# A change to a kernel

A Trainium2 kernel in raw Bass. Each change is traced through the code before it is run; then its result is given, and at the end why.

## The inputs

From the reference program:

~~~python
D_MODEL = 1024
BATCH = 1
SEQ = 512
DEPTH = 2
PLE_DIM = 256
HEAD_DIM = 64
N_Q_HEADS = 16
N_KV_HEADS = 4
Q_PER_KV = N_Q_HEADS // N_KV_HEADS
WINDOW = 128
BLOCK = 128
ROPE_THETA = 10000.0
ATT_Q = N_Q_HEADS * HEAD_DIM
ATT_KV = N_KV_HEADS * HEAD_DIM
RW_HEADS = 16
RW_HEAD = 64
RW_DIM = RW_HEADS * RW_HEAD
DECAY_RANK = 64
ICLR_RANK = 64
GATE_RANK = 160
RW_SHIFT_COLS = 3 * RW_DIM + DECAY_RANK + ICLR_RANK + GATE_RANK
D_IN = ATT_Q + 2 * ATT_KV + RW_SHIFT_COLS + 2 * D_MODEL
FFN_DIM = 2816
CONV_W = 3
NORM_EPS = 1e-6
GN_EPS = 64e-5
POOL_WINDOWS = (2, 4, 8, 16)
N_POOL_GROUPS = len(POOL_WINDOWS)
POOL_GROUP_DIM = D_MODEL // 8
POOL_DIM = N_POOL_GROUPS * POOL_GROUP_DIM
N_HEADS = D_MODEL // 128
QK_NOPE = 64
QK_ROPE = 32
V_DIM = 64
Q_LORA = 384
KV_LORA = 256
ATTN_DIM = N_HEADS * V_DIM
Q_BLOCK = 128
D_FF = 4 * D_MODEL
N_MOD = 6
EPS = 1e-6
IN_SPLITS = (POOL_DIM, Q_LORA, KV_LORA, QK_ROPE, D_MODEL, D_MODEL)
D_IN_2 = sum(IN_SPLITS)
def setup_inputs(seed=0):
    out = dict(first_inputs(seed))
    for name, value in second_inputs(seed + 1).items():
        if name != "x":
            out[name + "_2"] = value
    return out
def setup_inputs(seed=0):
    import zlib
    import numpy as np
    out = dict(_drawn_inputs(seed))
    spreads = {}
    factors = {'att_sinks': 4.512,
     'rw_gn_b': 5.179,
     'conv_b': 4.865,
     'ln1_g_2': 8.0,
     'ln2_g_2': 8.0,
     'b_ada_2': 6.409,
     'q_norm_g_2': 8.0,
     'w_uq_2': 5.505,
     'kv_norm_g_2': 8.0,
     'w_uk_2': 6.332,
     'pool_scale_2': 8.0,
     'final_g_2': 2.828}
    for name, (base, spread) in spreads.items():
        noise = np.random.default_rng([zlib.crc32(name.encode()), seed]).standard_normal(out[name].shape)
        drawn = base * np.exp(spread * noise) if base else spread * noise
        out[name] = __import__('jax').numpy.asarray(drawn.astype(out[name].dtype))
    for name, factor in factors.items():
        out[name] = (out[name] * factor).astype(out[name].dtype)
    return out
~~~

## The kernel

This version passes the check below. Parts that the changes do not touch are left out, as marked.

~~~python
from contextlib import ExitStack
import numpy as np
import concourse.bass as bass
from concourse import mybir
F32 = mybir.dt.float32
F32R = mybir.dt.float32r
I32 = mybir.dt.int32
BF16 = mybir.dt.bfloat16
ACT = mybir.ActivationFunctionType
ALU = mybir.AluOpType
AX = mybir.AxisListType
ADD, SUB, MUL, MAX = ALU.add, ALU.subtract, ALU.mult, ALU.max
P = 128
TOK = 512
BLK = 4
D = 1024
KD = D // P
LAYERS = 2
UNIT = 1024
RAW = 2
SLOTS = 3
# ... lines 22 to 25 left out
ADA, ADA_LAG, SUM_LAG = 2, 3, 4
ADA_W, ADA_K = 512, 2
# ... lines 28 to 44 left out
QT, KVT = 3, 2
FT2 = 4 * D // P
MODS = 48
# ... lines 48 to 71 left out
        self.at = {n: i + 1 for i, n in enumerate(names)}
# ... lines 73 to 79 left out
    return dict(zip(names, made)), sorted(m.num for m in made)
# ... lines 81 to 88 left out
def norm_square_act(act, s, b, name, i, src):
    if i >= 2:
        act.wait_ge(s[name + "_ss"], i - 1)
    act.activation(b["sq"][:, i % 2], src, ACT.Square).then_inc(s[name + "_sq"], 1)
def table_act(act, b, name, func):
    at = WARM.index(name)
    act.activation(b["warm"][:, at:at + 1], b["c"]("eps6"), func)
def norm_root_act(act, s, b, name, n, dim):
    rt = b["rtn" if name == "nx" else "rt"]
    act.wait_ge(s[name + "_ss"], n)
    act.activation(rt[:], b["ps"][:, b["norm_bank"], 0:BLK], ACT.Sqrt, scale=1.0 / dim, bias=b["c"]("eps6")) \
        .then_inc(s[name + "_rt"], 1)
def norm_act(act, s, b, name, src, n, dim, ready=None):
    for i in range(n):
        if ready:
            act.wait_ge(*ready(i))
        norm_square_act(act, s, b, name, i, src(i))
    norm_root_act(act, s, b, name, n, dim)
# ... lines 107 to 122 left out
def norm_sum_pe(pe, s, b, name, i, n):
    pe.wait_ge(s[name + "_sq"], i + 1)
    column_sums(pe, b, b["sq"][:, i % 2], i == 0, i == n - 1).then_inc(s[name + "_ss"], 1)
# ... lines 126 to 130 left out
        last = column_sums(pe, b, b["sq"][:, i % 2], False, i == KD - 1)
    last.then_inc(s[name + "_ss"], 1)
def norm_spread_pe(pe, s, b, name):
    if name != "n1":
        pe.wait_ge(s[name + "_rs"], 1)
    rt = b["rtn" if name == "n1" else "rt"]
    for c in range(BLK):
        last = pe.transpose(b["rstd"][:, c * P:(c + 1) * P], rt[:, c:c + 1].broadcast_to([P, P]), b["c"]("ident"))
    last.then_inc(s[name + "_sp"], 1)
def norm_pe(pe, s, b, name, n):
    for i in range(n):
        norm_sum_pe(pe, s, b, name, i, n)
    norm_spread_pe(pe, s, b, name)
def norm_dve(dve, s, name, b):
    dve.wait_ge(s[name + "_rt"], 1)
    dve.reciprocal(b["rt"][:], b["rt"][:]).then_inc(s[name + "_rs"], 1)
    dve.wait_ge(s[name + "_sp"], 1)
# ... lines 148 to 150 left out
def split_matmuls(pe, ps, left, right, n, start=True, stop=True):
    last = None
    for k in range(n):
        for i, (a, c) in enumerate(((0, 0), (0, 1), (1, 0))):
            last = pe.matmul(ps, left[a](k), right[c](k), start=start and k == 0 and i == 0,
                             stop=stop and k == n - 1 and i == 2)
    return last
def tiles_of(high, low):
    return (lambda k: high[:, k]), (lambda k: low[:, k])
def columns_of(unit, n, at=0, width=P, j=0, m=P):
    def part(x):
        w = x[:, at:at + n * width].rearrange("p (k n) -> p k n", k=n)
        return lambda k: w[:, k, j:j + m]
    return part(unit[0]), part(unit[1])
# ... lines 165 to 168 left out
class Ring:
    def __init__(self, s, b):
        self.s, self.b, self.u = s, b, 0
    def take(self, pe):
        slot = weight_slot(self.b, self.u)
# ... lines 174 to 177 left out
class HighParts:
    def __init__(self, s, b, freed):
        self.s, self.b, self.freed, self.u = s, b, freed, LEAD
    def upto(self, act, n):
        while self.u < min(n, len(self.freed) + self.b["leads"]):
            u = self.u
            act.wait_ge(self.s[f"w_in{u % RAW}"], 16 * (u // RAW))
            if u >= SLOTS:
                act.wait_ge(*self.freed[u - SLOTS])
            act.activation(self.b["Whi"][:, weight_slot(self.b, u)], self.b["raw"][:, raw_slot(self.b, u)], ACT.Copy).then_inc(self.s["w_hi"], 1)
            self.u += 1
    def around(self, act, u):
        self.upto(act, u + SLOTS)
def low_parts(pool, s, b, first, end, pieces=1):
    for u in range(max(first, LEAD), end):
        pool.wait_ge(s["w_hi"], u - LEAD + 1)
        slot = weight_slot(b, u)
# ... lines 195 to 198 left out
def stream_loads(sp, s, b, first, end, beside=None):
    for u in range(first, end):
        if u >= RAW + LEAD:
            sp.wait_ge(s["w_lo"], u - RAW - LEAD + 1)
        units, total = b["units"], b["units"].shape[0]
# ... lines 204 to 212 left out
def mods_dve(dve, s, b, m):
    g, kp = m // ADA_N, m % ADA_N
    sums, made = b["ps"][:, MOD_BANK], b["macc"][:, g % 2]
    w = b["ada"][:, m % ADA].rearrange("p (k n) -> p k n", k=ADA_K)
    dve.wait_ge(s[f"ada_in{m % ADA}"], 16 * (m // ADA + 1))
    if kp == ADA_N - 1 and g >= 2:
        dve.wait_ge(s["m_p"], 4 * (g - 1))
    for i in range(ADA_K):
        col = b["cact"][:, ADA_K * kp + i:ADA_K * kp + i + 1]
        if kp == 0 and i == 0:
            if m:
                dve.wait_ge(s["md_v"], ADA_K * m)
            dve.tensor_scalar(sums, w[:, i], col, None, MUL).then_inc(s["md_v"], 1)
        else:
            dve.wait_ge(s["md_v"], ADA_K * m + i)
            last = kp == ADA_N - 1 and i == ADA_K - 1
            dve.scalar_tensor_tensor(out=made if last else sums, in0=w[:, i], scalar=col, in1=sums, op0=MUL, op1=ADD) \
                .then_inc(s["md_v"], 1)
# ... lines 231 to 238 left out
def split_act(act, s, name, b, high, n, shift=None, extra=None):
    for i in range(n):
        if extra:
            extra(i)
        act.wait_ge(s[name + "_t"], i + 1)
        if shift:
            act.activation(high[:, i], b["t2"][:, i % 2], ACT.Identity, bias=shift(i)).then_inc(s[name + "_hi"], 1)
        else:
            act.activation(high[:, i], b["t2"][:, i % 2], ACT.Copy).then_inc(s[name + "_hi"], 1)
def split_dve(dve, s, name, b, make, high, low, n, shift=None):
    def tile(i):
        if i >= 2:
            dve.wait_ge(s[name + "_lo"], i - 1)
        make(i, b["t2"][:, i % 2]).then_inc(s[name + "_t"], 1)
    tile(0)
    for i in range(n):
        if i + 1 < n:
            tile(i + 1)
        dve.wait_ge(s[name + "_t"], i + 1)
        dve.wait_ge(s[name + "_hi"], i + 1)
        if shift:
            dve.scalar_tensor_tensor(out=low[:, i], in0=b["t2"][:, i % 2], scalar=shift(i), in1=high[:, i].bitcast(F32),
                                     op0=ADD, op1=SUB).then_inc(s[name + "_lo"], 1)
        else:
            dve.tensor_tensor(low[:, i], b["t2"][:, i % 2], high[:, i].bitcast(F32), SUB) \
                .then_inc(s[name + "_lo"], 1)
def scaled(dve, b, src, gain):
    return lambda i, dst: dve.scalar_tensor_tensor(out=dst, in0=src[:, i], scalar=gain(i), in1=b["rstd"][:], op0=MUL, op1=MUL)
# ... lines 267 to 273 left out
def angle_steps(dve, s, b, name, freq, names):
    tab = b["tab_" + name]
    ang, pos, turn, red = tab[:, 0], tab[:, 1].bitcast(I32), tab[:, 2], tab[:, 3]
    step = s[name + "_step"]
    for x in names:
        at = ANGLE(0, x)
# ... lines 280 to 294 left out
        elif x[0] in "bc":
# ... lines 296 to 307 left out
PREP_V = Steps("c0", "c1", "c2", "c3", "kkr", "cx", "big", "rn", "kk", "b", "na", "nr", "kf", "ks", "rk",
# ... lines 309 to 327 left out
POST_V = Steps("d", "rr", "rw", "yn", "ya", "o", "og", "yh", "yl")
# ... lines 329 to 340 left out
def shared_order():
# ... lines 342 to 363 left out
    banks, before, last = {}, {}, {}
# ... lines 365 to 367 left out
        elif key in START_BANK:
# ... lines 369 to 375 left out
        banks[key], before[key] = bank, last.get(bank)
        last[bank] = key
# ... lines 378 to 415 left out
    high, low = columns_of(ring.held, KD)
    at = n * part
    last = split_matmuls(pe, rwkv_bank(b, "g", p, x), (lambda k: high(at + k), lambda k: low(at + k)),
                         tiles_of(b["hh"][:, at:at + n], b["hl"][:, at:at + n]), n, start=part == 0, stop=part == parts - 1)
# ... lines 420 to 426 left out
    high, low = columns_of(ring.held, KD)
    at = n * part
    last = split_matmuls(pe, rwkv_bank(b, "q", i), (lambda k: high(at + k), lambda k: low(at + k)),
                         tiles_of(b["hh"][:, at:at + n], b["hl"][:, at:at + n]), n, start=part == 0, stop=part == parts - 1)
# ... lines 431 to 435 left out
def rwkv_lora_pe(pe, s, b, ring, p):
# ... lines 437 to 439 left out
    banks = [claim(pe, s, b, "g", p, y) for y in "wa"]
# ... lines 441 to 446 left out
    ps = claim(pe, s, b, "g", p, "g")
    if p:
        pe.wait_ge(s["front_a"], FRONT_A(p - 1, "trV"))
    split_matmuls(pe, ps, columns_of(w, 2, at=2 * P), tiles_of(b["loh"][:, 1:3], b["lol"][:, 1:3]), 2).then_inc(s["gemm_p"], 1)
# ... lines 451 to 458 left out
        last = pe.transpose(ps[:, c * P:(c + 1) * P], wide[:, c * P:(c + 1) * P], b["c"]("ident"))
# ... lines 460 to 465 left out
    ps = claim(pe, s, b, "ssq", p)
# ... lines 467 to 469 left out
    ps = claim(pe, s, b, "rn", p)
    pe.wait_ge(s["prep_v"], PREP_V(p, "rn"))
    head_spread(pe, ps, b["sqk"], b).then_inc(s["ssq_p"], 1)
def rwkv_turn_pe(pe, s, b, p, x):
    q = p % 2
    src, step = {"trA": (b["ar"][:, q, :, 0], "na"), "trB": (b["bh"], "bh"), "trK": (b["kh"], "kh"), "trV": (b["v"][:, q], "v")}[x]
# ... lines 476 to 493 left out
    ps = b["ps"][:, TR_BANK[x]]
    for c in range(BLK):
        blk = src[:, c] if x == "trA" else src[:, c * P:(c + 1) * P]
        last = pe.transpose(ps[:, c * P:(c + 1) * P], blk, b["c"]("ident"))
# ... lines 498 to 645 left out
    ps = claim(pe, s, b, "post", p, x)
    if x == "mean":
        pe.wait_ge(s["tail_v"], TAIL_V(p, "Y"))
        last = pe.matmul(ps, b["c"]("bd"), b["y"][:], start=True, stop=True)
    elif x == "var":
        pe.wait_ge(s["post_a"], POST_A(p, "sq"))
        last = head_sums(pe, ps, b["ysq"], b)
    else:
        pe.wait_ge(s["post_v"], POST_V(p, "rw"))
        last = head_spread(pe, ps, b["ysq"], b)
# ... lines 656 to 665 left out
        elif x in "wa":
# ... lines 667 to 699 left out
    ps = b["ps"][:, TR_BANK[x]]
# ... lines 701 to 769 left out
def rwkv_mix_dve(dve, s, b, p, names="rkv"):
    dst = {"r": b["r"][:], "k": b["k"][:], "v": b["v"][:, p % 2]}
    for x in names:
        j = "rkv".index(x)
        step = b["dz"][:, 2 if p == 0 and x == "r" else j]
# ... lines 775 to 795 left out
def rwkv_prep1_dve(dve, s, b, p):
    done = lambda x: dve.wait_ge(s["prep_v"], PREP_V(p, x))
# ... lines 798 to 802 left out
def rwkv_rn_dve(dve, s, b, p):
    done = lambda x: dve.wait_ge(s["prep_v"], PREP_V(p, x))
# ... lines 805 to 808 left out
def rwkv_prep2_dve(dve, s, b, p):
    done = lambda x: dve.wait_ge(s["prep_v"], PREP_V(p, x))
# ... lines 811 to 835 left out
def rwkv_prep3_dve(dve, s, b, p):
    done = lambda x: dve.wait_ge(s["prep_v"], PREP_V(p, x))
# ... lines 838 to 933 left out
def rwkv_out_dve(dve, s, b, p, names):
    done = lambda x: dve.wait_ge(s["post_v"], POST_V(p, x))
    ps = rwkv_bank(b, "post", p, "rr")
# ... lines 937 to 962 left out
def rwkv_pe(pe, s, b, ring):
    pair = [ring.take(pe) for _ in range(2)]
# ... lines 965 to 979 left out
    for p in range(PAIRS):
# ... lines 981 to 986 left out
        def amid(l):
# ... lines 988 to 1086 left out
def rwkv_dve(dve, s, b):
    def mixed(i):
        dve.wait_ge(s["lo_z"], i + 1)
        dve.tensor_tensor(b["dz"][:, i], b["zp"][:, i, 0:TOK], b["zp"][:, i, 1:TOK + 1], SUB).then_inc(s["lo_d"], 1)
# ... lines 1091 to 1093 left out
    def low(i):
        dve.wait_ge(s["lo_hi"], i + 1)
        dve.tensor_tensor(b["lol"][:, i], b["lo"][:, i], b["loh"][:, i].bitcast(F32), SUB).then_inc(s["lo_lo"], 1)
# ... lines 1097 to 1199 left out
def attention_pe(pe, s, b, ring):
    h = tiles_of(b["hh"], b["hl"])
# ... lines 1202 to 1206 left out
    for i in range(QEARLY, 10):
# ... lines 1208 to 1212 left out
        split_matmuls(pe, b["ps"][:, i % 4], columns_of(w, KD), h, KD).then_inc(s["qkv_p"], 1)
# ... lines 1214 to 1275 left out
def attention_act(act, s, b, high):
    for i in range(QEARLY, 10):
# ... lines 1278 to 1284 left out
        act.activation(b["zr"][:, i % 2], b["ps"][:, i % 4], ACT.Identity, scale=HD ** -0.5 if i < 8 else 1.0).then_inc(s["q_z"], 1)
# ... lines 1286 to 1288 left out
    for t in range(BLK):
        act.wait_ge(s["qkv_p"], 15 + t)
        act.activation(b["vtok"][:, t], b["ps"][:, t, 0:256], ACT.Copy).then_inc(s["v_z"], 1)
# ... lines 1292 to 1303 left out
    def out_high(m):
        act.wait_ge(s["pv_p"], 2 * m + 2)
        act.activation(b["aoh"][:, m], b["ps"][:, 6 + m % 2], ACT.Copy).then_inc(s["ao_hi"], 1)
    exps(0, 0)
    exps(0, 1)
    for m in range(PAIRS):
        for nn in range(2):
# ... lines 1311 to 1318 left out
            if nn:
                act.activation(b["PT"][:, 2], ps, ACT.Copy).then_inc(s["pt_a"], 1)
            else:
                act.activation(b["PT"][:, 0, 1:4:2], ps[:, 1:4:2], ACT.Copy).then_inc(s["pt_a"], 1)
    out_high(PAIRS - 1)
def attention_dve(dve, s, b):
# ... lines 1325 to 1346 left out
    def denominators(m):
# ... lines 1348 to 1350 left out
        dve.reciprocal(b["rd"][:, m], b["rd"][:, m]).then_inc(s["normp_v"], 1)
    def out_low(m):
        dve.wait_ge(s["ao_hi"], m + 1)
        dve.tensor_tensor(b["aol"][:, m], b["ps"][:, 6 + m % 2], b["aoh"][:, m].bitcast(F32), SUB).then_inc(s["ao_lo"], 1)
# ... lines 1355 to 1389 left out
def gated_pe(pe, s, b, ring, sources):
    for t in range(4):
        for i, (src, ready) in enumerate(sources):
            if t == 0 and ready:
                pe.wait_ge(*ready)
            for j in range(2):
# ... lines 1396 to 1399 left out
                split_matmuls(pe, b["ps"][:, 2 * i + j], columns_of(w, KD), src, KD).then_inc(s["gate_p"], 1)
def mixed_high_act(act, s, b, first, end):
    act.wait_ge(s["gate_p"], 8 * 3 + 4)
    for i in range(first, end):
        act.wait_ge(s["gate_v"], MIX_V(i // 2, f"m{i % 2}"))
        act.activation(b["hh"][:, i], b["mixed"][:, i], ACT.Copy).then_inc(s["mx_hi"], 1)
def mixed_low_dve(dve, s, b, first, end):
    for i in range(first, end):
        dve.wait_ge(s["mx_hi"], i + 1)
        dve.tensor_tensor(b["hl"][:, i], b["mixed"][:, i], b["hh"][:, i].bitcast(F32), SUB).then_inc(s["mx_lo"], 1)
def gated_act(act, s, b, high, unit, units, extra=None, amid=None):
    for t in range(4):
        if extra:
            extra(t)
        for i in range(4):
            if amid:
                amid(t, i)
# ... lines 1417 to 1423 left out
        for i in range(4, units):
            high.around(act, unit(t, i))
    mixed_high_act(act, s, b, KD - 2, KD)
def gated_dve(dve, s, b, out, extra=None):
    for t in range(4):
# ... lines 1429 to 1433 left out
            dve.wait_ge(s["gate_p"], 8 * t + 5 + i)
            dve.wait_ge(s["gate_a"], 4 * t + i + 1)
            dve.tensor_tensor(b["sg"][:, i], b["sg"][:, i], b["ps"][:, 4 + i], MUL).then_inc(s["gate_v"], 1)
        dve.wait_ge(s["gate_v"], MIX_V(t, "b1"))
# ... lines 1438 to 1445 stand in the diff
def split_pair(pe, ready, banks, units, b, done):
    for k in range(KD):
        pe.wait_ge(ready, k + 1)
        for ps, w in zip(banks, units):
            last = split_matmuls(pe, ps, columns_of(w, 1, at=k * P), tiles_of(b["hh"][:, k:k + 1], b["hl"][:, k:k + 1]), 1,
# ... lines 1451 to 1456 stand in the diff
            pair = [ring.take(pe) for _ in range(2)]
            split_pair(pe, ready, [b["ps"][:, i] for i in range(2)], pair, b, done)
        elif m >= 2:
            w = ring.take(pe)
# ... lines 1461 to 1464 left out
            split_product(pe, b["ps"][:, m % 4], w, b).then_inc(done, 1)
    summed_squares_pe(pe, s, b, name)
def copy_act(act, b, mm, copied, dst, high, first, after, n=8, func=ACT.Copy):
    for m in range(n):
        high.around(act, first + m)
# ... lines 1470 to 1476 stand in the diff
        dve.scalar_tensor_tensor(out=b["t2"][:, i % 2], in0=y[:, i], scalar=gain(i), in1=b["rstd"][:], op0=MUL, op1=MUL) \
# ... lines 1478 to 1483 stand in the diff
UP_A = Steps("ca", "cb")
UP_V = Steps("a1", "a2", "b1", "b2")
def ffn_order(tiles, part_units):
    order, at = [], []
# ... lines 1488 to 1502 left out
    return order, dict(zip(order, at)), u
# ... lines 1504 to 1508 left out
def down_pe(pe, s, b, ring, part, m, tiles):
# ... lines 1510 to 1512 left out
    if m == 0:
        pe.wait_ge(s["g_lo"], g + n)
    i = KD * part + m
    if tiles == FT and i < PAIRED:
        if i >= 2:
            pe.wait_ge(s["dn_v"], i - 1)
    elif i >= 3:
        pe.wait_ge(s["dn_v"], i - 2)
    right = [lambda k, x=x: x[:, (g + k) % GRING] for x in (b["gh"], b["gl"])]
    split_matmuls(pe, b["ps"][:, down_bank(i, tiles)], columns_of(w, n), right, n).then_inc(s["dn_p"], 1)
# ... lines 1523 to 1525 left out
def ffn_pe(pe, s, b, ring):
    for at, key in enumerate(FFN1[0]):
        if 0 <= at - SUM_LAG < MODS and (at - SUM_LAG) % ADA_N == ADA_N - 1:
            mods_pe(pe, s, b, (at - SUM_LAG) // ADA_N)
        if key[0] == "up":
            i, j = key[1:]
# ... lines 1532 to 1543 stand in the diff
            down_pe(pe, s, b, ring, key[1], key[2], FT)
            if key[2] == KD - 1:
                summed_squares_pe(pe, s, b, "n4")
        elif key[2] == 0:
            pe.wait_ge(s["mods_v"], 1)
            last_down_pe(pe, s, b, ring, FT)
def last_down_pe(pe, s, b, ring, tiles):
# ... lines 1551 to 1554 left out
    for first, end in ((0, early), (early, n)):
        pe.wait_ge(s["g_lo"], g + end)
        right = [lambda k, x=x: x[:, (g + first + k) % GRING] for x in (b["gh"], b["gl"])]
        for m in range(OPEN):
            i = KD * (parts - 1) + m
            if first == 0:
                held.append(ring.take(pe))
                pe.wait_ge(s["dn_v"], i - 2)
            left = [lambda k, x=x: x(first + k) for x in columns_of(held[m], n)]
            last = split_matmuls(pe, b["ps"][:, down_bank(i, tiles)], left, right, end - first, start=first == 0, stop=end == n)
            if end == n:
                last.then_inc(s["dn_p"], 1)
def ffn_act(act, s, b, high, first):
    def gelu(i):
        act.wait_ge(s["up_v"], UP_V(i, "a2"))
        act.activation(b["ps"][:, 2 * (i % 2)], b["acc"][:, 2 * (i % 2)], ACT.Gelu_apprx_tanh).then_inc(s["up_ge"], 1)
    def g_high(i):
        act.wait_ge(s["up_g"], i + 1)
        if i >= GRING:
            act.wait_ge(s["dn_p"], KD * ((i - GRING) // PART + 1))
        act.activation(b["gh"][:, i % GRING], b["ps"][:, 2 * (i % 2)], ACT.Copy).then_inc(s["g_hi"], 1)
    for key in FFN1[0]:
        high.around(act, first + FFN1[1][key])
        if key[0] == "up":
            i, j = key[1:]
# ... lines 1580 to 1592 stand in the diff
                g_high(i)
        elif key[1] == PARTS1 - 1:
            for m in (key[2] - 1,) if key[2] < KD - 1 else range(key[2] - 1, KD):
                if m >= 0:
                    act.wait_ge(s["dn_v"], KD * (PARTS1 - 1) + m + 1)
                    summed_square_act(act, s, b, "n4", m, b["yT"][:, m])
def down_dve(dve, s, b, part, m):
    i = KD * part + m
    dve.wait_ge(s["dn_p"], i + 1)
    ps = b["ps"][:, down_bank(i, FT)]
    if part == 0:
        dve.tensor_copy(b["yT"][:, m], ps).then_inc(s["dn_v"], 1)
    else:
        dve.tensor_tensor(b["yT"][:, m], b["yT"][:, m], ps, ADD).then_inc(s["dn_v"], 1)
def ffn_dve(dve, s, b):
    def product(i):
        dve.wait_ge(s["up_ge"], i + 1)
        dve.wait_ge(s["up_v"], UP_V(i, "b2"))
        bank = b["ps"][:, 2 * (i % 2)]
        dve.tensor_tensor(bank, bank, b["acc"][:, 2 * (i % 2) + 1], MUL).then_inc(s["up_g"], 1)
    def g_low(i):
        dve.wait_ge(s["g_hi"], i + 1)
        dve.tensor_tensor(b["gl"][:, i % GRING], b["ps"][:, 2 * (i % 2)], b["gh"][:, i % GRING].bitcast(F32), SUB).then_inc(s["g_lo"], 1)
    for at, key in enumerate(FFN1[0]):
        if at == MODS + SUM_LAG + 1:
            dve.wait_ge(s["m_p"], MODS)
            dve.tensor_copy(b["mods"][:, b["layer"]], b["ps"][:, b["norm_bank"], 0:MODS]).then_inc(s["mods_v"], 1)
        if key[0] == "down":
            down_dve(dve, s, b, key[1], key[2])
            if key[1] == PARTS1 - 1:
                square_sum_dve(dve, s, b, "n4", key[2] - 2)
            if at < MODS:
                mods_dve(dve, s, b, at)
# ... lines 1626 to 1645 stand in the diff
    out = [(s["lo_mm"], i + 1) for i in range(3)]
    for p in range(PAIRS):
        out += [(s["gemm_p"], GEMM(p, x)) for x in ("rkgv" if p else "krgv")]
    out += [(s["qkv_p"], i + 1) for i in range(10)] + [(s["qkv_p"], 14), (s["qkv_p"], 18)]
    out += [(s["gate_p"], i + 1) for i in range(32)]
    out += [(s["wo_p"], i + 1) for i in range(KD)]
    for key in FFN1[0]:
        out.append((s["up_p"], 2 * key[1] + key[2] + 1) if key[0] == "up" else (s["dn_p"], KD * key[1] + key[2] + 1))
    out += [(s["e_p"], 4), (s["e_p"], 8)] + [(s["pg_p"], i + 1) for i in range(KD)]
# ... lines 1655 to 1657 left out
AT_WO = AT_GATE + 32
AT_FFN = AT_WO + KD
AT_E = AT_FFN + FFN1[2]
AT_PG = AT_E + 2
UNITS1 = AT_PG + KD
def enter_layer(b, layer, units, next_units):
    b["layer"], b["units"], b["next_units"] = layer, units, next_units
    b["leads"] = LEAD if next_units is not None else 0
def leave_layer(b):
    total = b["units"].shape[0]
    b["slot0"], b["raw0"] = (b["slot0"] + total) % SLOTS, (b["raw0"] + total) % RAW
def first_block(nc, b, stream, stream_after, ple, ada, positions):
    names = ["tb2" + x for x in TABLE_SEMS] + ["tab_out", "n1_sp"] + \
# ... lines 1671 to 1677 stand in the diff
        def sb(into, name, *shape, dt=F32):
            b[name] = into.enter_context(nc.sbuf_tensor(name, [P, *shape], dt))
        sb(ctx, "hh", KD, TOK, dt=F32R)
        sb(ctx, "hl", KD, TOK, dt=F32R)
        b["p"] = lambda name, i: b["par"][:, b["layer"], PAR1[name] + i:PAR1[name] + i + 1]
        with ExitStack() as c:
            rwkv_buffers(c, nc, b)
        with ExitStack() as c:
            for name, *shape in (("t1", 2, TOK), ("t2", 2, TOK), ("sq", 2, TOK), ("sacc", TOK)):
                sb(c, name, *shape)
            with ExitStack() as c2:
                for name in ("aoh", "aol"):
                    sb(c2, name, KD, TOK, dt=F32R)
                with ExitStack() as c3:
                    for name, *shape in (("qk", 10, TOK), ("vtok", BLK, 256), ("zr", 2, TOK), ("sm", 3, 8, 256),
                                         ("PT", BLK, 4, P), ("top", PAIRS, 8, 3), ("parts", PAIRS, 8, 2), ("rd", PAIRS, 8)):
                        sb(c3, name, *shape)
# ... lines 1695 to 1700 left out
                    sb(c3, "sg", 4, TOK)
                    sb(c3, "tab_tb2", 4, TOK)
            with ExitStack() as c2:
                sb(c2, "yT", KD, TOK)
# ... lines 1705 to 1711 stand in the diff
                    sb(c3, "ph", 2, TOK, dt=F32R)
                    sb(c3, "pl", 2, TOK, dt=F32R)
                    sb(c3, "eT", KD, TOK)
        freed = freed_units1(s)
        assert len(freed) == UNITS1
        ffn_done = (s["dn_p"], KD * PARTS1)
        for layer in range(LAYERS):
            enter_layer(b, layer, stream[layer], stream[layer + 1] if layer + 1 < LAYERS else stream_after[0])
            with nc.Block() as block:
                @block.sync
                def _(sp):
                    sp.dma_start(b["park_x"], b["xT"][:]).then_inc(s["x_out"], 16)
# ... lines 1724 to 1726 left out
                    sp.dma_start(b["xT"][:], b["park_x"]).then_inc(s["x_back"], 16)
# ... lines 1728 to 1750 left out
                def _(pool):
# ... lines 1752 to 1761 left out
                    pool.wait_ge(s["p_hi"], 1)
                    pool.tensor_tensor(b["pl"][:], b["pT"][:], b["ph"][:].bitcast(F32), SUB).then_inc(s["p_lo"], 1)
                    low_parts(pool, s, b, AT_PG, AT_PG + 1)
                    for i in range(KD):
# ... lines 1766 to 1768 left out
                        pool.tensor_tensor(b["hl"][:, i], b["xT"][:, i], b["hh"][:, i].bitcast(F32), SUB).then_inc(s["h3_lo"], 1)
                    low_parts(pool, s, b, AT_PG + 2, UNITS1 + b["leads"])
                @block.tensor
                def _(pe):
                    ring = Ring(s, b)
                    h = tiles_of(b["hh"], b["hl"])
                    norm_spread_pe(pe, s, b, "n1")
                    rwkv_pe(pe, s, b, ring)
                    pe.wait_ge(s["post_a"], POST_A(PAIRS - 1, "sd"))
                    attention_pe(pe, s, b, ring)
                    gated_pe(pe, s, b, ring, ((h, None), (h, None), (tiles_of(b["aoh"], b["aol"]), (s["ao_lo"], PAIRS)),
                                              (tiles_of(b["yrh"], b["yrl"]), (s["y_back"], 32 * PAIRS))))
# ... lines 1781 to 1787 stand in the diff
                        if m % 4 == 0:
                            w = ring.take(pe)
                        if m == 0:
                            pe.wait_ge(s["p_lo"], 1)
                        if m >= 4:
                            pe.wait_ge(s["e_z"], m - 3)
                        split_matmuls(pe, b["ps"][:, m % 4], columns_of(w, 2, width=512, j=m % 4 * P), tiles_of(b["ph"], b["pl"]), 2) \
                            .then_inc(s["e_p"], 1)
                    pe.wait_ge(s["e_z"], 6)
                    project_pe(pe, s, b, ring, s["pg_p"], s["pg_z"], s["h3_lo"], "n5", (s["e_z"], KD))
                    norm_spread_pe(pe, s, b, "n5")
                    for i in range(KD):
                        norm_sum_pe(pe, s, b, "nx", i, KD)
                @block.scalar
                def _(act):
                    high = HighParts(s, b, freed)
                    high.upto(act, 2)
                    split_act(act, s, "h1", b, b["hh"], KD, extra=lambda i: high.upto(act, 3 if i == 5 else 2))
# ... lines 1806 to 1815 left out
                            act.wait_ge(s["tb2_sin"], 2)
                            act.dma_start(b["park_tab"][:, 1], b["tab_tb2"][:, 3]).then_inc(s["tab_out"], 16)
                    gated_act(act, s, b, high, lambda t, i: AT_GATE + 8 * t + i, 8, sines)
                    table_act(act, b, "n2", ACT.Sqrt)
                    def square_y(m):
                        act.wait_ge(s["wo_z"], m + 1)
# ... lines 1822 to 1829 stand in the diff
                    act.activation(b["ph"][:], b["pT"][:], ACT.Copy).then_inc(s["p_hi"], 1)
                    for m in range(KD):
                        high.around(act, AT_E + m // 4)
                        act.wait_ge(s["e_p"], m + 1)
                        act.activation(b["eT"][:, m], b["ps"][:, m % 4], ACT.Copy).then_inc(s["e_z"], 1)
                        act.wait_ge(s["res2"], 2 * m + 2)
                        act.activation(b["hh"][:, m], b["xT"][:, m], ACT.Copy).then_inc(s["h3_hi"], 1)
                    for m in range(KD):
# ... lines 1838 to 1845 left out
                        summed_square_act(act, s, b, "n5", m, b["yT"][:, m])
                    norm_root_act(act, s, b, "n5", 1, D)
                    norm_act(act, s, b, "nx", lambda i: b["xT"][:, i], KD, D, lambda i: (s["res3"], 2 * i + 2))
                @block.vector
                def _(dve):
                    dve.wait_ge(s["n1_sp"], 1)
                    split_dve(dve, s, "h1", b, scaled(dve, b, b["xT"], lambda i: b["p"]("mix_pre", i)), b["hh"], b["hl"], KD)
                    dve.wait_ge(s["zeroed"], 1)
                    rwkv_dve(dve, s, b)
                    attention_dve(dve, s, b)
                    gated_dve(dve, s, b, b["mixed"],
                              lambda t: angle_steps(dve, s, b, "tb2", "freq2", list(ANGLE.at)[(0, 5, 9, 15)[t]:(5, 9, 15, 15)[t]]))
                    for i in range(1, KD - 2):
# ... lines 1859 to 1867 stand in the diff
                    residual_dve(dve, s, b, s["res2"], b["yT"], lambda i: b["p"]("ffn_post", i))
                    for m in range(KD):
                        dve.wait_ge(s["pg_z"], m + 1)
                        dve.wait_ge(s["e_z"], m + 1)
                        dve.tensor_tensor(b["yT"][:, m], b["t1"][:, m % 2], b["eT"][:, m], MUL).then_inc(s["pg_v"], 1)
                        square_sum_dve(dve, s, b, "n5", m - 1)
                    norm_dve(dve, s, "n5", b)
                    residual_dve(dve, s, b, s["res3"], b["yT"], lambda i: b["p"]("ple", i))
# ... lines 1876 to 1881 left out
HEAD_SEMS = ["bada_v", "g1s", "z_p", "z_z", "kr_p", "kr_v", "q_p", "uq_z",
             "perm_p", "rope_v", "uv_p", "uv_z", "kr_g", "score_p", "soft_v", "soft_a", "tr_p", "pt_a", "pv_p",
             "pn_v", "ao_hi", "ao_lo", "pool_s", "pool_m", "pool_d", "pool_hi", "pool_lo", "pm_p", "pm_hi", "pm_lo",
             "gate_p", "gate_a", "gate_v", "wo_p", "res1", "g2s",
             "f1_p", "f1_a", "f1_v", "g_hi", "g_lo", "dn_p", "dn_v", "mx_hi", "mx_lo", "w_in0", "w_in1", "w_hi", "w_lo",
             *[n + x for n in ("h1", "cq", "ck", "h2") for x in SPLIT_SEMS]]
# ... lines 1888 to 1901 left out
def wide_gemm(pe, s, b, i, w, n, width, j):
    right = tiles_of(b["cqh"], b["cql"]) if n == QT else tiles_of(b["ckh"], b["ckl"])
    split_matmuls(pe, b["ps"][:, Q_BANK[i]], columns_of(w, n, width=width, j=j * P), right, n).then_inc(s["q_p"], 1)
def second_pe(pe, s, b):
    ring = Ring(s, b)
    norm_spread_pe(pe, s, b, "n1")
    pair = [ring.take(pe) for _ in range(2)]
    split_pair(pe, s["h1_lo"], [b["ps"][:, i] for i in range(2)], pair, b, s["z_p"])
    def z_tile(i):
# ... lines 1911 to 1913 left out
        split_product(pe, b["ps"][:, i % 4], w, b).then_inc(s["z_p"], 1)
# ... lines 1915 to 1959 left out
    for t in range(BLK):
        pe.wait_ge(*((s["uq_z"], copied(8 + t)) if t < 2 else (s["uv_z"], t - 1)))
        left = [lambda k, x=x: x[:, k, t * P:(t + 1) * P] for x in (b["ckh"], b["ckl"])]
        split_matmuls(pe, b["ps"][:, 4 + t % 2], left, tiles_of(*right), KVT).then_inc(s["uv_p"], 1)
# ... lines 1964 to 1992 left out
    for key in FFN2[0]:
        if key[0] == "up":
            i = key[1]
            if i == 0:
                pair = [ring.take(pe) for _ in range(2)]
# ... lines 1998 to 2003 left out
            split_product(pe, b["ps"][:, i % 4], w, b).then_inc(s["f1_p"], 1)
# ... lines 2005 to 2011 left out
def gated2_pe(pe, s, b, ring):
    for t in range(4):
        for i in range(4):
# ... lines 2015 to 2020 left out
                    split_matmuls(pe, b["ps"][:, 4 + g], columns_of(w, 1, at=g * P), tiles_of(b["poolh"][:, g:g + 1], b["pooll"][:, g:g + 1]), 1) \
# ... lines 2022 to 2025 left out
            split_product(pe, b["ps"][:, i], w, b).then_inc(s["gate_p"], 1)
        for i, src in enumerate((tiles_of(b["yph"], b["ypl"]), tiles_of(b["aoh"], b["aol"]))):
# ... lines 2028 to 2030 left out
            for j in range(2):
                if t:
                    pe.wait_ge(s["gate_v"], MIX_V(t - 1, "ab"[i] + str(j)))
                split_matmuls(pe, b["ps"][:, 4 + 2 * i + j], columns_of(w, 4, width=256, j=j * P), src, 4).then_inc(s["gate_p"], 1)
def second_act(act, s, b, freed):
    high = HighParts(s, b, freed)
    high.upto(act, 2)
    split_act(act, s, "h1", b, b["hh"], KD, lambda i: b["mod"][:, i:i + 1], extra=lambda i: high.upto(act, 3 if i == 5 else 2))
    def z_copy(i):
        high.around(act, i)
        act.wait_ge(s["z_p"], i + 1)
        if i == 5:
            act.activation(b["kr"][64:96], b["ps"][64:96, i % 4], ACT.Copy).then_inc(s["z_z"], 1)
        else:
            dst = b["cq"][:, i] if i < 3 else b["ckv"][:, i - 3] if i < 5 else b["u"][:, i - 6, 16:16 + TOK]
            act.activation(dst, b["ps"][:, i % 4], ACT.Copy).then_inc(s["z_z"], 1)
# ... lines 2047 to 2066 left out
    for i in range(10):
        high.around(act, Q_UNIT[i])
        act.wait_ge(s["q_p"], i + 1)
        ps = b["ps"][:, Q_BANK[i]]
        if i < 2:
            act.activation(b["zr2"][:, i], ps, ACT.Copy).then_inc(s["uq_z"], 1)
        else:
            dst, h = (b["qh"], 2 * (i - 2)) if i < 6 else (b["kh2"], 2 * (i - 6))
            for u in range(2):
                act.activation(dst[0:NOPE, h + u], ps[half(u)], ACT.Copy).then_inc(s["uq_z"], 1)
    high.around(act, AT2_UV)
    table_act(act, b, "exp", ACT.Exp)
    for t in range(BLK):
        act.wait_ge(s["uv_p"], t + 1)
        act.activation(b["vtok2"][:, t], b["ps"][:, 4 + t % 2], ACT.Copy).then_inc(s["uv_z"], 1)
# ... lines 2082 to 2089 left out
    def out_high(j):
        act.wait_ge(s["pv_p"], 2 * j + 2)
        act.activation(b["aoh"][:, j], b["ps"][:, 6 + j % 2], ACT.Copy).then_inc(s["ao_hi"], 1)
    exps(0)
    for h in range(H2):
# ... lines 2095 to 2098 left out
        for n in range(BLK):
# ... lines 2100 to 2102 left out
            act.activation(b["PT2"][:, KOFF[n]:KOFF[n] + n + 1].rearrange("k x q -> k (x q)"), b["ps"][:, 4 + n % 2, 0:(n + 1) * P],
                           ACT.Copy).then_inc(s["pt_a"], 1)
    out_high(H2 // 2 - 1)
    for g in range(4):
        act.wait_ge(s["pool_d"], g + 1)
        act.activation(b["poolh"][:, g], b["u"][:, g, 16:16 + TOK], ACT.Copy).then_inc(s["pool_hi"], 1)
    def pooled(t, i):
        if t == 0 and i == 3:
            for g in range(4):
                act.wait_ge(s["pm_p"], g + 1)
                act.activation(b["yph"][:, g], b["ps"][:, 4 + g], ACT.Copy, scale=b["p2"]("ps", g)).then_inc(s["pm_hi"], 1)
    gated_act(act, s, b, high, gate2_unit, 6, amid=pooled)
    table_act(act, b, "n2", ACT.Sqrt)
    for m in range(KD):
        if m + 1 < KD:
            high.around(act, AT2_WO + m + 1)
        act.wait_ge(s["res1"], m + 1)
# ... lines 2120 to 2122 left out
    def g_high(i):
        act.wait_ge(s["f1_v"], i + 1)
        if i >= GRING:
            act.wait_ge(s["dn_p"], KD * ((i - GRING) // PART + 1))
        act.activation(b["gh"][:, i % GRING], b["gt"][:, i % 4], ACT.Copy).then_inc(s["g_hi"], 1)
    for key in FFN2[0]:
        high.around(act, AT2_FFN + FFN2[1][key])
        if key[0] == "up":
            i = key[1]
            act.wait_ge(s["f1_p"], i + 1)
            if i >= 4:
                act.wait_ge(s["g_lo"], i - 3)
# ... lines 2135 to 2140 left out
        elif key[1] == PARTS2 - 1:
            for m in (key[2] - 1,) if key[2] < KD - 1 else range(key[2] - 1, KD):
                if m >= 0:
                    act.wait_ge(s["dn_v"], KD * (PARTS2 - 1) + m + 1)
                    summed_square_act(act, s, b, "nx", m, b["xT"][:, m])
    norm_root_act(act, s, b, "nx", 1, D)
def second_dve(dve, s, b):
    dve.tensor_tensor(b["mod"][:], b["mods"][:, b["layer"]], b["p2s"]("bada", 0, MODS), ADD).then_inc(s["bada_v"], 1)
# ... lines 2149 to 2194 left out
    def out_low(j):
        dve.wait_ge(s["ao_hi"], j + 1)
        dve.tensor_tensor(b["aol"][:, j], b["ps"][:, 6 + j % 2], b["aoh"][:, j].bitcast(F32), SUB).then_inc(s["ao_lo"], 1)
    soft(0)
    soft(1)
    for h in range(H2):
        q = h % 2
        dve.wait_ge(s["soft_a"], 4 * h + 4)
        dve.reciprocal(b["sum2"][:, q], b["sum2"][:, q]).then_inc(s["pn_v"], 1)
# ... lines 2204 to 2212 left out
    for g in range(4):
        dve.wait_ge(s["pool_hi"], g + 1)
        dve.tensor_tensor(b["pooll"][:, g], b["u"][:, g, 16:16 + TOK], b["poolh"][:, g].bitcast(F32), SUB).then_inc(s["pool_lo"], 1)
    for g in range(4):
        dve.wait_ge(s["pm_hi"], g + 1)
        dve.scalar_tensor_tensor(out=b["ypl"][:, g], in0=b["ps"][:, 4 + g], scalar=b["p2"]("ps", g), in1=b["yph"][:, g].bitcast(F32),
                                 op0=MUL, op1=SUB).then_inc(s["pm_lo"], 1)
    gated_dve(dve, s, b, b["mixed"])
    for m in range(KD):
        dve.wait_ge(s["wo_p"], m + 1)
        dve.scalar_tensor_tensor(out=b["xT"][:, m], in0=b["ps"][:, m % 4], scalar=b["mod"][:, 16 + m:17 + m], in1=b["xT"][:, m],
                                 op0=MUL, op1=ADD).then_inc(s["res1"], 1)
# ... lines 2225 to 2231 left out
    def g_low(i):
        dve.wait_ge(s["g_hi"], i + 1)
        dve.tensor_tensor(b["gl"][:, i % GRING], b["gt"][:, i % 4], b["gh"][:, i % GRING].bitcast(F32), SUB).then_inc(s["g_lo"], 1)
    for key in FFN2[0]:
# ... lines 2236 to 2243 left out
        else:
            i, m = KD * key[1] + key[2], key[2]
            dve.wait_ge(s["dn_p"], i + 1)
            if i >= KD:
                dve.wait_ge(s["dn_v"], i - KD + 1)
            dve.scalar_tensor_tensor(out=b["xT"][:, m], in0=b["ps"][:, 4 + i % 3], scalar=b["mod"][:, 40 + m:41 + m], in1=b["xT"][:, m],
                                     op0=MUL, op1=ADD).then_inc(s["dn_v"], 1)
# ... lines 2251 to 2300 left out
        sb(ctx, "hh", KD, TOK, dt=F32R)
        sb(ctx, "hl", KD, TOK, dt=F32R)
# ... lines 2303 to 2391 left out
def layout1(a):
# ... lines 2393 to 2402 left out
    last = np.zeros((L, P, KD, P), np.float32)
    last[..., :32] = ktiles(w, slice(lo0 + 256, lo0 + 288))
    units = [tile(w, lo0), tile(w, lo0 + P), unit_of(last)]
# ... lines 2406 to 2444 left out
def layout2(a):
    L = LAYERS
    ada, w = a["w_ada_2"], a["w_in_2"]
    def tile(m, c, k=slice(None)):
        return unit_of(ktiles(m, slice(c, c + P))[:, :, k])
    last = np.zeros((L, P, KD, P), np.float32)
    last[..., NOPE:QK] = ktiles(w, slice(1152, 1184))
    units = [tile(w, 512 + P * i) for i in range(QT + KVT)] + [unit_of(last)] + [tile(w, P * i) for i in range(4)]
# ... lines 2453 to 2574 left out
def shared_buffers(ctx, nc):
# ... lines 2576 to 2581 left out
    b["xT"] = ctx.enter_context(nc.sbuf_tensor("xT", [P, KD, TOK], F32))
# ... lines 2583 to 2592 left out
    b["ps"] = ctx.enter_context(nc.psum_tensor("ps", [P, 8, TOK], F32))
# ... lines 2594 to 2618 left out
~~~

## The check

Each version is built for the chip and then run in the instruction-level simulator with its race detector on. The run must end, and the outputs must be finite and agree with the reference within bounds. A version can fail by a data race, a semaphore race, a deadlock, NaN or inf, wrong values, a read of memory that it has not written, or a refusal by the build. The simulator fills memory that was never written with NaN and refuses most reads of bytes that still belong to an earlier tile. The race detector takes semaphore waits and drains, with what follows from them, as order. Queue order serves between TensorE's matmuls and transposes, except in the row-tile case below; on another engine it does not order a compute instruction's write after an earlier compute instruction's read, whatever the distance. It also counts as data races, when nothing orders them, two engines on one PSUM bank and 32-partition quadrant, reads included; two matmuls from different row tiles of one tiling mode into one bank and quadrant; and two Pool instructions in which different Q7 cores both read or both write the same 16 partitions, the cores being counted from each operand's start partition. A wait on an engine's compute instruction covers its earlier compute instructions. Most reads of SBUF or PSUM bytes last written under another tensor's name are refused, padding included.

## Change 1, to the kernel above

~~~diff
--- before.py
+++ after.py
@@ -1438,8 +1438,10 @@
         for j in range(2):
             dve.tensor_tensor(out[:, 2 * t + j], b["sg"][:, j], b["sg"][:, 2 + j], ADD).then_inc(s["gate_v"], 1)
     mixed_low_dve(dve, s, b, KD - 2, KD)
-def split_product(pe, ps, w, b):
+def split_product(pe, ps, w, b, amid=None):
     for k in range(KD):
+        if amid and k == amid[0]:
+            amid[1]()
         last = split_matmuls(pe, ps, columns_of(w, 1, at=k * P), tiles_of(b["hh"][:, k:k + 1], b["hl"][:, k:k + 1]), 1,
                              start=k == 0, stop=k == KD - 1)
     return last
@@ -1451,6 +1453,15 @@
                                  start=k == 0, stop=k == KD - 1)
             if k == KD - 1:
                 last.then_inc(done, 1)
+def summed_pair(pe, s, b, name, banks, units, done):
+    for k in range(KD):
+        pe.wait_ge(s["h2_lo"], k + 1)
+        for ps, w in zip(banks, units):
+            last = split_matmuls(pe, ps, columns_of(w, 1, at=k * P), tiles_of(b["hh"][:, k:k + 1], b["hl"][:, k:k + 1]), 1,
+                                 start=k == 0, stop=k == KD - 1)
+            if k == KD - 1:
+                last.then_inc(done, 1)
+        norm_sum_pe(pe, s, b, name, k, KD)
 def project_pe(pe, s, b, ring, done, copied, ready, name, later=None):
     for m in range(KD):
         if m == 0:
@@ -1470,7 +1481,11 @@
         act.wait_ge(mm, m + 1)
         act.activation(dst[:, m], b["ps"][:, m % 4], func).then_inc(copied, 1)
         after(m)
-def residual_dve(dve, s, b, step, y, gain):
+def raw_low(dve, s, b, i, gain):
+    dve.wait_ge(s["h2_hi"], i + 1)
+    dve.scalar_tensor_tensor(out=b["hl"][:, i], in0=b["xT"][:, i], scalar=gain, in1=b["hh"][:, i].bitcast(F32), op0=MUL, op1=SUB) \
+        .then_inc(s["h2_lo"], 1)
+def residual_dve(dve, s, b, step, y, gain, behind=None):
     for i in range(KD):
         if i >= 2:
             dve.wait_ge(step, 2 * (i - 1))
@@ -1478,6 +1493,10 @@
             .then_inc(step, 1)
         dve.wait_ge(step, 2 * i + 1)
         dve.tensor_tensor(b["xT"][:, i], b["xT"][:, i], b["t2"][:, i % 2], ADD).then_inc(step, 1)
+        if behind:
+            for k in (i - 1,) if i < KD - 1 else (i - 1, i):
+                if k >= 0:
+                    behind(k)
 def scale_dve(dve, s, b, done, src, dst, gain, n=KD):
     for i in range(n):
         scaled(dve, b, src, gain)(i, dst[:, i]).then_inc(done, 1)
@@ -1532,12 +1551,13 @@
             if i == 0:
                 if j == 0:
                     pair = [ring.take(pe) for _ in range(2)]
-                    split_pair(pe, s["h2_lo"], [b["ps"][:, x] for x in range(2)], pair, b, s["up_p"])
+                    summed_pair(pe, s, b, "n3", [b["ps"][:, x] for x in range(2)], pair, s["up_p"])
                 continue
             w = ring.take(pe)
             if i >= 2:
                 pe.wait_ge(*((s["up_v"], UP_V(i - 2, "b2")) if j else (s["g_lo"], i - 1)))
-            split_product(pe, b["ps"][:, 2 * (i % 2) + j], w, b).then_inc(s["up_p"], 1)
+            split_product(pe, b["ps"][:, 2 * (i % 2) + j], w, b, amid=(1, lambda: norm_spread_pe(pe, s, b, "n3")) if i == 1 and j == 0 else None) \
+                .then_inc(s["up_p"], 1)
         elif key[1] < PARTS1 - 1:
             down_pe(pe, s, b, ring, key[1], key[2], FT)
         elif key[2] >= OPEN:
@@ -1580,13 +1600,13 @@
             slot = 2 * (i % 2) + j
             if j == 1:
                 gelu(i)
-            act.wait_ge(s["up_p"], 2 * i + j + 1)
+            elif i:
+                g_high(i - 1)
+            act.wait_ge(s["up_n"], 2 * i + j + 1)
             if i >= 2 and j == 1:
                 act.wait_ge(s["up_g"], i - 1)
             act.activation(b["acc"][:, slot], b["ps"][:, slot], ACT.Identity, scale=b["p"]("cw2", j * FT + i),
                            bias=b["p"]("cb", j * FT + i)).then_inc(s["up_a"], 1)
-            if j == 0 and i:
-                g_high(i - 1)
             if j == 1 and i == FT - 1:
                 high.upto(act, first + FFN1[1][("down", PARTS1 - 1, OPEN - 1)] + 1)
                 table_act(act, b, "n4", ACT.Sqrt)
@@ -1626,20 +1646,24 @@
             continue
         i, j = key[1:]
         slot = 2 * (i % 2) + j
+        if i == 0 and j == 0:
+            dve.wait_ge(s["r3_a"], 1)
+        dve.wait_ge(s["up_p"], 2 * i + j + 1)
+        dve.tensor_tensor(b["ps"][:, slot], b["ps"][:, slot], b["r3"][:], MUL).then_inc(s["up_n"], 1)
+        if j == 0 and i:
+            g_low(i - 1)
+        if at < MODS:
+            mods_dve(dve, s, b, at)
         dve.wait_ge(s["up_a"], UP_A(i, ("ca", "cb")[j]))
         dve.scalar_tensor_tensor(out=b["acc"][:, slot, 1:TOK], in0=b["ps"][:, slot, 0:TOK - 1], scalar=b["p"]("cw1", j * FT + i),
                                  in1=b["acc"][:, slot, 1:TOK], op0=MUL, op1=ADD).then_inc(s["up_v"], 1)
         dve.wait_ge(s["up_v"], UP_V(i, "ab"[j] + "1"))
         dve.scalar_tensor_tensor(out=b["acc"][:, slot, 2:TOK], in0=b["ps"][:, slot, 0:TOK - 2], scalar=b["p"]("cw0", j * FT + i),
                                  in1=b["acc"][:, slot, 2:TOK], op0=MUL, op1=ADD).then_inc(s["up_v"], 1)
-        if j == 0 and i:
-            g_low(i - 1)
         if j == 1:
             product(i)
             if i == FT - 1:
                 g_low(i)
-        if at < MODS:
-            mods_dve(dve, s, b, at)
 def norms(*names):
     return [n + x for n in names for x in NORM_SEMS]
 def freed_units1(s):
@@ -1671,7 +1695,7 @@
         [f"ada_in{i}" for i in range(ADA)] + ["md_v", "m_p", "mods_v"] + [f"w_in{i}" for i in range(RAW)] + ["w_hi", "w_lo", "ple_in", "zeroed", "x_out", "x_back"] + \
         norms("n2", "n3", "n4", "n5", "nx") + [n + x for n in ("h1", "h2") for x in SPLIT_SEMS] + \
         ["res1", "res2", "res3"] + RWKV_SEMS + ATT_SEMS + ["gate_p", "gate_a", "gate_v", "mx_hi", "mx_lo", "wo_p", "wo_z"] + \
-        ["up_p", "up_a", "up_v", "up_ge", "up_g", "g_hi", "g_lo", "dn_p", "dn_v", "p_hi", "p_lo", "e_p", "e_z",
+        ["up_p", "up_n", "r3_a", "up_a", "up_v", "up_ge", "up_g", "g_hi", "g_lo", "dn_p", "dn_v", "p_hi", "p_lo", "e_p", "e_z",
          "h3_hi", "h3_lo", "pg_p", "pg_z", "pg_v"]
     with ExitStack() as ctx:
         s, every = semaphores(ctx, nc, names)
@@ -1705,7 +1729,7 @@
                 with ExitStack() as c3:
                     for name in ("gh", "gl"):
                         sb(c3, name, GRING, TOK, dt=F32R)
-                    for name, *shape in (("acc", 4, TOK), ("ada", ADA, UNIT), ("macc", 2, ADA_W)):
+                    for name, *shape in (("r3", TOK), ("acc", 4, TOK), ("ada", ADA, UNIT), ("macc", 2, ADA_W)):
                         sb(c3, name, *shape)
                 with ExitStack() as c3:
                     sb(c3, "pT", 2, TOK)
@@ -1781,7 +1805,6 @@
                     pe.wait_ge(s["gate_a"], 16)
                     project_pe(pe, s, b, ring, s["wo_p"], s["wo_z"], s["mx_lo"], "n2")
                     norm_spread_pe(pe, s, b, "n2")
-                    norm_pe(pe, s, b, "n3", KD)
                     ffn_pe(pe, s, b, ring)
                     norm_spread_pe(pe, s, b, "n4")
                     for m in range(KD):
@@ -1822,8 +1845,13 @@
                         summed_square_act(act, s, b, "n2", m, b["yT"][:, m])
                     copy_act(act, b, s["wo_p"], s["wo_z"], b["yT"], high, AT_WO, square_y)
                     norm_root_act(act, s, b, "n2", 1, D)
-                    norm_act(act, s, b, "n3", lambda i: b["xT"][:, i], KD, D, lambda i: (s["res1"], 2 * i + 2))
-                    split_act(act, s, "h2", b, b["hh"], KD)
+                    for i in range(KD):
+                        act.wait_ge(s["res1"], 2 * i + 2)
+                        act.activation(b["hh"][:, i], b["xT"][:, i], ACT.Copy, scale=b["p"]("ffn_pre", i)).then_inc(s["h2_hi"], 1)
+                        norm_square_act(act, s, b, "n3", i, b["xT"][:, i])
+                    norm_root_act(act, s, b, "n3", KD, D)
+                    act.wait_ge(s["n3_sp"], 1)
+                    act.activation(b["r3"][:], b["rstd"][:], ACT.Copy).then_inc(s["r3_a"], 1)
                     ffn_act(act, s, b, high, AT_FFN)
                     norm_root_act(act, s, b, "n4", 1, D)
                     act.wait_ge(s["ple_in"], 16)
@@ -1859,9 +1887,10 @@
                         square_sum_dve(dve, s, b, "n2", i)
                     norm_dve(dve, s, "n2", b)
                     dve.wait_ge(s["x_back"], 16)
-                    residual_dve(dve, s, b, s["res1"], b["yT"], lambda i: b["p"]("mix_post", i))
-                    norm_dve(dve, s, "n3", b)
-                    split_dve(dve, s, "h2", b, scaled(dve, b, b["xT"], lambda i: b["p"]("ffn_pre", i)), b["hh"], b["hl"], KD)
+                    residual_dve(dve, s, b, s["res1"], b["yT"], lambda i: b["p"]("mix_post", i),
+                                 lambda i: raw_low(dve, s, b, i, b["p"]("ffn_pre", i)))
+                    dve.wait_ge(s["n3_rt"], 1)
+                    dve.reciprocal(b["rt"][:], b["rt"][:]).then_inc(s["n3_rs"], 1)
                     dve.wait_ge(s["tab_out"], 32)
                     ffn_dve(dve, s, b)
                     norm_dve(dve, s, "n4", b)
~~~

### Trace

1. Hunks in order.
 - `split_product` gains `amid`, a callback run before the matmuls of one k.
 - `summed_pair` is new: the pair of products in banks 0 and 1 on `h2_lo`, with `norm_sum_pe` after each k.
 - `raw_low` is new (`hl` from `xT`, gain and `hh`; waits `h2_hi`, increments `h2_lo`), and `residual_dve` gains `behind`.
 - `ffn_pe`: up(0,0) uses `summed_pair`; up(1,0) runs `norm_spread_pe(..., "n3")` before k = 1 in bank 2.
 - `ffn_act`: `g_high(i - 1)` moves ahead and the wait becomes `up_n`.
 - `ffn_dve`: waits `r3_a` once, waits `up_p`, multiplies the bank by `r3`, increments `up_n`; `g_low` and `mods_dve` move up.
 - Semaphores `up_n`, `r3_a` and buffer `r3` (512 fp32, 2 KiB a partition) are added.
 - PE loses `norm_pe(... "n3")`. Act writes `hh` with the gain, squares, takes the root, waits `n3_sp` and copies `rstd` to `r3`. DVE drops `norm_dve` and `split_dve` for a bare reciprocal.

2. Residual and raw parts on DVE. At i = 0 nothing is behind. At i = 1 `raw_low(0)` waits `h2_hi` 1; Act reaches it after `res1` 2, which the two DVE operations of i = 0 give. At i = 4 `raw_low(3)` waits `h2_hi` 4, for which Act needs `res1` 8, already issued. At i = 7 `raw_low(6)` and then `raw_low(7)` run, the latter on `res1` 16. Does `raw_low` read `xT` too early? Act waited on the DVE write before its `h2_hi` increment, so the wait on `h2_hi` carries the order.

3. Squares against sums. Act squares i into `sq[i % 2]`; at i = 2 it waits `n3_ss` 1. PE at k = 0 needs `h2_lo` 1, then `n3_sq` 1. `raw_low(0)` needs only `h2_hi` 1, before square 0. At k = 7, `h2_lo` 8 and `n3_sq` 8 arrive, since Act square 7 needs `n3_ss` 6, which PE gives after k = 5. No circle here. The open groups lie in banks 0 and 1 plus the norm bank. The `first_mm` clearing covers one 2 KiB bank, as the Trainium skill's PSUM page says, so banks 0 and 1 do not disturb each other. The bank of `rstd` is in a left-out line; the former `split_pair` already wrote banks 0 and 1 while DVE read `rstd`.

4. Is `hh` free when Act rewrites it? The wait on `res1` follows `n2_sp`, which PE gives after the whole `project_pe`, so the readers of the old `hh` and `hl` are done.

5. The root. `norm_root_act` waits `n3_ss` 8 and increments `n3_rt`; DVE waits 1, takes the reciprocal and increments `n3_rs`. Then Act runs `act.wait_ge(s["n3_sp"], 1)` before its copy into `r3`, and only afterwards `ffn_act(act, s, b, high, AT_FFN)`.

6. Who gives `n3_sp`? Only the spread inside up(1,0). In `ffn_pe`, key up(0,0) takes two units (AT_FFN and AT_FFN+1); up(0,1) does `continue`; up(1,0) first executes `w = ring.take(pe)` for unit AT_FFN+2, and only then `split_product`, whose k = 1 calls the spread. The unit order agrees with `freed_units1`, one entry per up key.

7. Is unit AT_FFN+2 made before Act stops on `n3_sp`? The high part of this unit comes from Act alone, in `HighParts.upto`. The last call before the stop is in `copy_act`: `high.around(act, first + m)` with first = AT_WO, m = 7. `around` is `upto(act, u + SLOTS)`, so n = AT_WO + 7 + 3 = AT_WO + 10. `AT_FFN = AT_WO + KD` = AT_WO + 8, so n = AT_FFN + 2. The loop `while self.u < min(n, ...)` ends with u = AT_FFN + 2; the last unit converted is AT_FFN + 1.

8. Could another call reach it? `gated_act` works at units below AT_WO. The new Act loop over `hh` and squares has no `high` call, nor have `norm_root_act` or the copy to `r3`. The first request for AT_FFN+2 is `high.around(act, first + FFN1[1][key])` in `ffn_act`, behind the wait. `LEAD` does not help: it offsets the start of the same per-layer index.

9. Does PE truly depend on that unit? Pool's `low_parts` has `pool.wait_ge(s["w_hi"], u - LEAD + 1)`, so the low part needs Act's increment. The lines of `Ring.take` after the slot are left out; a take that did not wait would let the matmul read weights with nothing ordering it after the Act and Pool writes. The passing code refills slots freely, which needs that wait. The chain is then: Act waits `n3_sp`; PE waits `w_lo` in take; Pool waits `w_hi`; Act would give it only after `n3_sp`.

10. Do other engines break it? DVE finishes the reciprocal, then stops at `dve.wait_ge(s["r3_a"], 1)`, which Act gives after `n3_sp`. SP only loads raw weights. Nothing else increments `n3_sp`. In the old code PE spread before any FFN take beyond the converted units, so the circle is new.

11. Remaining places. The multiply reads one PSUM input and one SBUF input, fp32 to PSUM, which VectorE may do. DVE's tap reads follow `up_a`, which follows `up_n`. Act's `g_high(i - 1)` needs `product(i - 1)`, issued in the previous up key; `g_low(i - 1)` follows it. `mods_dve` at trip 0 comes after `r3_a`, so it cannot meet the `rstd` copy. The 2 KiB total cannot be formed from the printed lines.

12. Weighing: the circle in steps 6 to 9 depends on counts, not timing, and is met in the first layer on every schedule. No earlier race shows in the printed lines. The forecast is a deadlock at the take of unit AT_FFN+2, with a race only if the hidden take lacked its wait.

Verdict before the run: it deadlocks (chance of passing: 4 in 100).

### Result

The version deadlocked.

~~~text
DeadlockException: Deadlock detected!
simulate(): machine quiescent with 53 timeline(s) still parked — deadlock:
  core 0 I-12331: parked on SemWait { wait: SyncWait { sync_type: semaphore, id: 150, ant_name: Some("n3_sp"), wait_mode: sem_ge_imm, wait_value: Some(1), wait_reg: None }, receive_overhead_ns: 8 }
  core 0 I-1280: parked on SemWait { wait: SyncWait { sync_type: semaphore, id: 133, ant_name: Some("w_hi"), wait_mode: sem_ge_imm, wait_value: Some(88), wait_reg: None }, receive_overhead_ns: 35 }
  core 0 I-14574: parked on SemWait { wait: SyncWait { sync_type: semaphore, id: 236, ant_name: Some("r3_a"), wait_mode: sem_ge_imm, wait_value: Some(1), wait_reg: None }, receive_overhead_ns: 11 }
[cut]
~~~

## Trying a fix

Steps 6 to 9 found it. I-12331 is Act's wait on `n3_sp` 1, I-14574 DVE's on `r3_a` 1, and I-1280, by the semaphore's user, Pool's on `w_hi` 88, likely unit AT_FFN+2. The rest is cut. Act must convert that unit before stopping.

~~~diff
--- before.py
+++ after.py
@@ -1851,4 +1851,5 @@
                         norm_square_act(act, s, b, "n3", i, b["xT"][:, i])
                     norm_root_act(act, s, b, "n3", KD, D)
+                    high.around(act, AT_FFN)
                     act.wait_ge(s["n3_sp"], 1)
                     act.activation(b["r3"][:], b["rstd"][:], ACT.Copy).then_inc(s["r3_a"], 1)
~~~

`around` asks for units below AT_FFN + 3, so AT_FFN+2 is made before the stop. Its slot was freed by the last `wo_p`, which is already given, and the first call in `ffn_act` then finds nothing left to do. Still open are the left-out order of the `ada` loads, now that the first `mods_dve` follows `r3_a`, and the shift of `acc` and `ada` by `r3`. Both look sound, so a pass is likely. Chance of passing: 82 in 100.

The patched version passed the check.

The run confirms that converting one unit before the stop breaks the circle; the patched version was not run on a chip. It cures the fault and adds no order that TensorE did not already need: the copy into `r3` cannot happen before that unit is taken. No part of the change is given up. The pass also clears the left-out `ada` order and the shifted buffers, which the forecast left open, for this check only.

## Why change 1 failed

The rule comes from the code: a queue cannot pass a wait whose increment needs an instruction later in that same queue. Before the change `norm_pe(pe, s, b, "n3", KD)` gave the spread ahead of `ffn_pe`, so the spread came before every FFN take, and Act depended on `n3_sp` only through `h2_t`, which DVE gave after it.

On a chip the same waits cannot be satisfied; the Trainium skill's page on hangs lists an unsatisfiable set of semaphore waits as a usual cause. Not run there.

The trace in hindsight. Steps 6 to 9 decided it, and the run of the patched version bears them out.

Step 10 is false in "SP only loads raw weights": SP also runs `sp.dma_start(b["park_x"], b["xT"][:])` and the copy back. This does not touch the circle.

Step 9 inferred the wait inside `Ring.take` from left-out lines, and step 6 assumed the order of the first FFN keys, whose builder is also left out. The results support both. The patched version keeps the open groups of step 3 and the accesses of step 11, and the check found no fault there.

To carry over. When an increment is moved later in its queue, or a new wait on it is added, check that nothing ahead of the increment needs, directly or through other queues, an instruction that stands behind a wait for it. Here that means comparing the last unit converted before the wait with the last unit taken before the spread.
